# A change to a kernel

A Trainium2 kernel in raw Bass. Each change is traced through the code before it is run; then its result is given, and at the end why.

## The inputs

From the reference program:

~~~python
D_MODEL = 1024
BATCH = 1
SEQ = 512
DEPTH = 2
GRID_W = 64
CTX_LEN = 256
HEAD_DIM = 128
A_Q_HEADS = 4
A_KV_HEADS = 2
B_Q_HEADS = 4
B_KV_HEADS = 2
A_GROUP = A_Q_HEADS // A_KV_HEADS
B_GROUP = B_Q_HEADS // B_KV_HEADS
A_QW = A_Q_HEADS * HEAD_DIM
A_KVW = A_KV_HEADS * HEAD_DIM
B_QW = B_Q_HEADS * HEAD_DIM
B_KVW = B_KV_HEADS * HEAD_DIM
ATTN_SECTIONS = (A_QW, A_KVW, A_KVW, B_QW, B_KVW, B_KVW)
ATTN_IN = A_QW + 2 * A_KVW + B_QW + 2 * B_KVW
ATTN_MIX = A_QW + B_QW
ATTN_SCALE = HEAD_DIM ** -0.5
Q_BLOCK = 128
WINDOW = 128
ROPE_THETA = 10000.0
ROPE_AXIS_DIM = HEAD_DIM // 2
GLA_HEADS = 4
GLA_KEY_DIM = D_MODEL // 2
GLA_VAL_DIM = D_MODEL
GLA_DK = GLA_KEY_DIM // GLA_HEADS
GLA_DV = GLA_VAL_DIM // GLA_HEADS
GLA_IN = 2 * GLA_KEY_DIM + 2 * GLA_VAL_DIM
GLA_GATE_RANK = 16
GLA_GATE_NORM = 16.0
GLA_CHUNK = 64
D_FF = 2816
CONV_W = 3
N_ATTN_LAYERS = (DEPTH + 1) // 2
N_GLA_LAYERS = DEPTH // 2
DEEPNORM_ALPHA = (2 * DEPTH) ** 0.25
EPS = 1e-6
def setup_inputs(seed: int = 0) -> dict:
    key = jax.random.key(seed)
    ks = jax.random.split(key, 23)
    def nrm(k, shape, scale):
        return jax.random.normal(k, shape, jnp.float32) * scale
    d, f = D_MODEL, D_FF
    na, ng = N_ATTN_LAYERS, N_GLA_LAYERS
    return {
        'x': nrm(ks[0], (BATCH, SEQ, d), 1.0),
        'c': nrm(ks[1], (BATCH, d), 1.0),
        'ctx': nrm(ks[2], (BATCH, CTX_LEN, d), 1.0),
        'c_ctx': nrm(ks[3], (d,), 1.0),
        'ada_w': nrm(ks[4], (DEPTH, d, 6 * d), 0.5 * d ** -0.5),
        'ada_b': nrm(ks[5], (DEPTH, 6 * d), 0.01),
        'ln_g': 1.0 + nrm(ks[6], (DEPTH, 2, d), 0.02),
        'ln_b': nrm(ks[7], (DEPTH, 2, d), 0.02),
        'ffn_w_up': nrm(ks[8], (DEPTH, d, 2 * f), d ** -0.5),
        'ffn_conv_w': nrm(ks[9], (DEPTH, CONV_W, 2 * f), CONV_W ** -0.5),
        'ffn_conv_b': nrm(ks[10], (DEPTH, 2 * f), 0.01),
        'ffn_w_down': nrm(ks[11], (DEPTH, f, d), DEEPNORM_BETA * f ** -0.5),
        'attn_w_in': nrm(ks[12], (na, d, ATTN_IN), d ** -0.5),
        'attn_q_norm': 1.0 + nrm(ks[13], (na, HEAD_DIM), 0.02),
        'attn_k_norm': 1.0 + nrm(ks[14], (na, HEAD_DIM), 0.02),
        'attn_sink': nrm(ks[15], (na, B_Q_HEADS), 0.5),
        'attn_w_out': nrm(ks[16], (na, ATTN_MIX, d), DEEPNORM_BETA * ATTN_MIX ** -0.5),
        'gla_w_in': nrm(ks[17], (ng, d, GLA_IN), d ** -0.5),
        'gla_w_a1': nrm(ks[18], (ng, 2, d, GLA_GATE_RANK), d ** -0.5),
        'gla_w_a2': nrm(ks[19], (ng, 2, GLA_GATE_RANK, GLA_KEY_DIM), GLA_GATE_RANK ** -0.5),
        'gla_b_a': 1.0 + nrm(ks[20], (ng, 2, GLA_KEY_DIM), 0.5),
        'gla_head_norm': 1.0 + nrm(ks[21], (ng, GLA_DV), 0.02),
        'gla_w_out': nrm(ks[22], (ng, GLA_VAL_DIM, d), DEEPNORM_BETA * GLA_VAL_DIM ** -0.5),
    }
def setup_inputs(seed=0):
    import zlib
    import numpy as np
    out = dict(_drawn_inputs(seed))
    spreads = {}
    factors = {'ctx': 4.134,
     'c_ctx': 3.07,
     'ada_b': 8.0,
     'ffn_conv_b': 25.443,
     'attn_q_norm': 8.0,
     'attn_k_norm': 8.0,
     'attn_sink': 64.0,
     'gla_w_a1': 3.751,
     'gla_w_a2': 3.864,
     'gla_b_a': 3.005,
     'gla_head_norm': 46.752}
    for name, (base, spread) in spreads.items():
        noise = np.random.default_rng([zlib.crc32(name.encode()), seed]).standard_normal(out[name].shape)
        drawn = base * np.exp(spread * noise) if base else spread * noise
        out[name] = jnp.asarray(drawn.astype(out[name].dtype))
    for name, factor in factors.items():
        out[name] = (out[name] * factor).astype(out[name].dtype)
    return out
~~~

## The kernel

This version passes the check below. Parts that the changes do not touch are left out, as marked.

~~~python
from contextlib import ExitStack, nullcontext
import concourse.bass as bass
from concourse import mybir
FP32 = mybir.dt.float32
FP32R = mybir.dt.float32r
ALU = mybir.AluOpType
ACT = mybir.ActivationFunctionType
AX = mybir.AxisListType
P = 128
D_MODEL = 1024
KT = D_MODEL // P
LAT = 512
CTX = 256
TOK = LAT + CTX
# ... lines 15 to 20 left out
FT = D_FF // P
FF_GROUPS = (8, 8, 6)
# ... lines 23 to 28 stand in the diff
ALPHA = 4 ** 0.25
EPS = 1e-6
# ... lines 31 to 38 left out
N_FFN = 2 * FT + KT * len(FF_GROUPS)
S_GLA = S_FFN0 + N_FFN
S_GLA_Q = S_GLA + 1 + GLA_HEADS
S_GLA_V = S_GLA_Q + GLA_HEADS
S_GLA_OUT = S_GLA_V + KT
# ... lines 44 to 66 left out
class Order:
    def __init__(self, engine, sem):
        self.engine, self.sem, self.n, self.extra = engine, sem, 0, 0
    def mark(self, instruction):
        instruction.then_inc(self.sem, 1)
        self.n += 1
        return self.n + self.extra
    def wait(self, value=None):
        self.engine.wait_ge(self.sem, self.n + self.extra if value is None else value)
# ... lines 76 to 80 left out
def trunk(nc, x_in, vec_in, rep_in, slabs_in, gates_in, first_in, ada_in, rope_in, band_in, eye_in, a2_in, level_in, out):
    ctx = ExitStack()
    with ctx:
        top = [(nc.sbuf_base + 31) // 32 * 32]
        def place(name, shape, dtype=FP32, at=None):
# ... lines 86 to 102 left out
        w_hi = [place(f"w_hi{j}", [KT * P], FP32R) for j in range(2)]
        w_lo = [place(f"w_lo{j}", [KT * P], FP32R) for j in range(2)]
        ada_at = top[0]
# ... lines 106 to 111 left out
        cond_rep_at = top[0]
# ... lines 113 to 126 left out
        def scratch(at, *shapes, dtype=FP32):
            got = []
            for name, shape in shapes:
                size = 4
                for n in shape:
                    size *= n
                got.append(nc.alloc_sbuf_tensor_at(name, [P, *shape], dtype, offset=at))
                at += (size + 31) // 32 * 32
            assert at <= nc.sbuf_usable_end, (shapes, at, nc.sbuf_usable_end)
            return got, at
# ... lines 137 to 143 left out
        [junk_o], _ = scratch(free_at + 4 * 4 * TOK, ("junk_o", [KT * P]))
        [sum1, sum2, tmp, acc_g, acc_v, hid_f, sq_t], _ = scratch(
            free_at, ("sum1", [TOK]), ("sum2", [TOK]), ("tmp", [2, TOK]), ("acc_g", [TOK]), ("acc_v", [TOK]),
            ("hid_f", [TOK]), ("sq_t", [2, TOK]))
# ... lines 148 to 158 stand in the diff
        assert q_in_end <= cond_rep_at + 8 * KT * P
        [o_buf, fold1, fold2, pairs, o_g, key_sides], _ = scratch(
# ... lines 161 to 163 left out
        k_tok = nc.alloc_sbuf_tensor_at("k_tok", [P, 5, P], FP32, offset=raw_at)
# ... lines 165 to 179 left out
        pm = [ctx.enter_context(nc.psum_tensor(f"pm{j}", [P, 1024], FP32)) for j in range(4)]
        names = ["split_hi", "split_lo", "slab_done", "psum_free", "ada_done", "ada_taken", "rep_in", "rep_done", "rep_spread",
                 "vec_in", "const_in", "cond_done", "ones_done", "x_ready",
                 "hid_ready", "act_seq", "dve_seq", "pool_seq", "out_done", "ssq_done", "squared", "normed",
# ... lines 184 to 190 stand in the diff
                 "o_std", "o_rms", "o_scaled", "o_gated", "o_hi_done", "o_ready", "exp_sink",
                 "var_done", "std2", "less_mean", "mean_done", "rms_done", "spread", "r_done", "squared_h",
                 "gate_hi", "gate_lo", "gate_done", "gate_copied", "gate_open", "added", "sink_done", "low_v", "low_p", "ln_scaled", "stat_a", "mean_b", "stat_copied", "key_r"]
        sem = {n: ctx.enter_context(nc.semaphore(n)) for n in names}
# ... lines 195 to 212 left out
        def col(name, k=0, n=1):
            return vec[:, bass.ds(VEC[name] + k, n)]
# ... lines 215 to 226 left out
        def bank_of(src, tokens=TOK):
            return src[:, 0:LAT] if tokens == LAT else src.rearrange("p (a b) -> p a b", b=512)[:, :, 0:HALF]
        def tile_for(v, tokens=TOK):
            return v if tokens == LAT else v.rearrange("p (a b) -> p a b", b=HALF)
# ... lines 231 to 242 left out
        def state_sum(j):
            return (pm[1][:, 256 * j:256 * (j + 1)] if j < 4 else pm[2][:, 0:256])
# ... lines 245 to 247 left out
        def square_of(h):
# ... lines 249 to 258 stand in the diff
        gate_bank = pm[2][:, LAT:2 * LAT]
        def gate_raw(i):
            return raw[1 + i % 2]
        def gate_slot(i):
            return (i + 1) % 2
# ... lines 264 to 281 left out
        def growing(b, slots, right):
            m = 1 << b
            first, apart = slots
# ... lines 285 to 301 left out
        def _(sp):
# ... lines 303 to 369 left out
            for i in range(12, 17):
                for u in range(4):
                    slab_load(4 * i + u + S_FFN0, u)
# ... lines 373 to 379 stand in the diff
            slab_load(S_GLA_OUT - 1, 0)
            def gate_load(i):
                if i < 2:
                    sp.wait_ge(sem["split_lo"], S_GLA_OUT - 3 + i)
                else:
                    sp.wait_ge(sem["gate_lo"], i - 1)
                sp.dma_start(gate_raw(i)[:, :], gates_in[i]).then_inc(gate_in[i % 2], 16)
            gate_load(0)
            gate_load(1)
            sp.wait_ge(sem["ld_done"], 2 * GLA_HEADS)
            sp.dma_start(level_f[:, :, :], level_in).then_inc(sem["level_in"], 16)
            for i in range(2, KT):
                gate_load(i)
            for u in range(2):
                sp.wait_ge(sem["gate_lo"], KT - 1 + u)
# ... lines 395 to 401 stand in the diff
                    slab_load(4 * i + u, u)
            slab_load(N_SLABS - 1, (N_SLABS - 1) % 4)
            for n in range(KT):
                sp.wait_ge(sem["h_ready"], n + 1)
                sp.dma_start(out[:, n, :], h_res[:, n, 0:LAT]).then_inc(sem["out_done"], 16)
            sp.wait_ge(sem["out_done"], 16 * KT)
        @block.tensor
        def _(pe):
            def slab_high_first(base, u, hi, lo, tokens, tiles=KT, banks=2):
                s = base + u
                slot, out_p = s % 2, pm[s % 2] if banks == 2 else pm[u % 4]
                pe.wait_ge(sem["split_hi"], s + 1)
                pe.wait_ge(sem["psum_free"], s + 1 - banks)
# ... lines 415 to 424 left out
            def slab(base, i, u, hi, lo, tokens, tiles=KT, ready=None, value=0, banks=2):
                s = base + u + i * 4
                slot, out_p = (base + u) % 2, pm[(base + u) % 2] if banks == 2 else pm[u % 4]
                pe.wait_ge(sem["split_lo"], s + 1)
                if not (isinstance(s, int) and s < 2):
                    pe.wait_ge(sem["psum_free"], s + 1 - banks)
# ... lines 431 to 447 left out
                            pe.wait_ge(sem["psum_free"], base)
# ... lines 449 to 460 left out
            def first_modulated(base, c, tokens):
                out_of = (lambda slot: pm[slot ^ base % 2]) if base != S_GLA else (lambda slot: pm[slot])
                pe.wait_ge(sem["split_lo"], base + 2)
                pe.wait_ge(sem["psum_free"], base)
# ... lines 465 to 469 left out
                def low(slot, k):
# ... lines 471 to 554 left out
                        pe.wait_ge(sem["psum_free"], S_ATTN_V - 1)
                    if j == 0 and t == 4:
                        pe.wait_ge(sem["psum_free"], S_ATTN_V)
# ... lines 558 to 631 left out
            def first_down(s, tokens, tiles, hidden):
                def tile(j, k):
                    slot = (s + j) % 2
# ... lines 635 to 642 left out
                pe.wait_ge(sem["psum_free"], s - 3)
# ... lines 644 to 647 left out
                pe.wait_ge(sem["psum_free"], s - 2)
# ... lines 649 to 672 left out
            stats(1)
            def logits(j):
# ... lines 675 to 687 stand in the diff
                if n == 1:
                    slab_high_first(S_GLA, n + 1, x_hi, x_lo, TOK)
                elif n > 1:
                    slab(S_GLA, 0, n + 1, x_hi, x_lo, TOK if n < GLA_HEADS else LAT)
# ... lines 692 to 694 left out
            def value_slab(g, j):
                s = S_GLA_V + 4 * g + j
                slot = s % 2
                pe.wait_ge(sem["split_lo"], s + 1)
                for t in range(TOK // P):
                    if (g, j, t) == (0, 0, 0):
                        pe.wait_ge(sem["psum_free"], S_GLA_Q)
                    if (g, j, t) == (0, 0, 2):
                        pe.wait_ge(sem["psum_free"], S_GLA_V - 1)
# ... lines 704 to 712 stand in the diff
                        k = 2 * j + kk
                        for x, w in ((x_hi, w_hi), (x_hi, w_lo), (x_lo, w_hi)):
                            last = pe.matmul(value_bank(g, t), x[:, k, t * P:(t + 1) * P], w[slot][:, 4 * P * kk:4 * P * (kk + 1)],
                                             start=(k == 0 and x is x_hi and w is w_hi), stop=(k == KT - 1 and x is x_lo))
# ... lines 717 to 723 left out
            def turn_keys(q):
# ... lines 725 to 729 left out
                    pe.wait_ge(sem["s_done"], 5 * q)
                for j, c in enumerate(SCAN[q % 2]):
                    last = pe.transpose(turned_key(j), k_out[:, c * P:(c + 1) * P], eye[:, :])
                last.then_inc(sem["k_turned"], 1)
            def chunk_states(q):
# ... lines 735 to 743 stand in the diff
                    pe.wait_ge(sem["level_used"], n - 1)
                if lv == 1:
                    pe.wait_ge(sem["q_set"], h + 1)
                if lv > 1:
                    pe.wait_ge(sem["q_grown"], (GLA_LEVELS - 1) * h + lv - 1)
                    pe.wait_ge(sem["k_merged"], (GLA_LEVELS - 1) * h + lv - 1)
# ... lines 750 to 758 left out
                    pe.wait_ge(sem["s_done"], 10 * (h + 1))
# ... lines 760 to 780 left out
            def gate_tiles(step_):
                if step_ not in GATE_STEPS:
                    return
                i, first, end = GATE_STEPS[step_]
                if first == 0:
                    pe.wait_ge(sem["gate_lo"], i + 1)
                    if i >= 1:
                        pe.wait_ge(sem["gate_copied"], i)
                slot = gate_slot(i)
                for k in range(first, end):
                    for w, x in ((w_hi, x_hi), (w_hi, x_lo), (w_lo, x_hi)):
                        last = pe.matmul(gate_bank, w[slot][:, k * P:(k + 1) * P], x[:, k, 0:LAT],
                                         start=(k == 0 and w is w_hi and x is x_hi), stop=(k == KT - 1 and w is w_lo))
                if end == KT:
                    last.then_inc(sem["gate_done"], 1)
# ... lines 796 to 803 stand in the diff
                        head_output(h - 1, (2 * b - 2, 2 * b - 1))
# ... lines 805 to 808 left out
                    if b == 6:
                        if h >= 1:
                            head_sums(h - 1)
# ... lines 812 to 817 stand in the diff
                    head_sums(GLA_HEADS - 1)
            first_slabs(S_GLA_OUT, o_hi2, o_lo2, LAT, [(k, sem["o_ready"], k + 1) for k in range(KT)],
                        before=last_head)
            slab_high_first(S_GLA_OUT, 2, o_hi2, o_lo2, LAT)
# ... lines 822 to 827 left out
        def _(act):
            order = Order(act, sem["act_seq"])
            def split(s, slot):
                act.wait_ge(raw_in[slot % 4], 16 * (s // 4 + 1) if isinstance(s, int) else s)
                act.activation(w_hi[slot % 2][:, :], raw[slot % 4][:, :], ACT.Copy).then_inc(sem["split_hi"], 1)
            def step(base, i, u, evacuate, first=False, ahead=True, out=None):
                s = base + u + 4 * i
                act.wait_ge(sem["slab_done"], s + 1)
                src = pm[(base + u) % 2 if out is None else out]
                if first:
                    evacuate(s, i, u, src)
                nxt = base + u + 2
                if ahead and not (isinstance(s, int) and s + 2 >= N_SLABS):
                    act.wait_ge(raw_in[nxt % 4], 16 * (nxt // 4 + 1) + 16 * i)
                    act.activation(w_hi[nxt % 2][:, :], raw[nxt % 4][:, :], ACT.Copy).then_inc(sem["split_hi"], 1)
                if not first:
                    evacuate(s, i, u, src)
# ... lines 845 to 884 left out
                act.activation(tile_for(qkv[:, bass.ds(s, 1), :].rearrange("p a b -> p (a b)")), bank_of(src), ACT.Copy).then_inc(sem["psum_free"], 1)
# ... lines 886 to 904 left out
            act.sem_inc(sem["psum_free"], N_ATTN_IN - S_ATTN_V)
# ... lines 906 to 954 left out
                    last.then_inc(sem["psum_free"], 1)
# ... lines 956 to 986 left out
            def ffn(base, layer, tokens):
                s0 = base
                done = FT * layer
                for g, tiles in enumerate(FF_GROUPS):
                    for part in ([range(1), act.Fori(1, tiles // 2)] if g == 0 else [act.Fori(0, tiles // 2)]):
                      with nullcontext(0) if isinstance(part, range) else part as i:
                        for u in range(4):
                            def evacuate(s, i, u, src):
# ... lines 995 to 998 left out
                                act.wait_ge(sem["acc_free"], pair + 1)
# ... lines 1000 to 1003 left out
                                if u % 2 == 1:
                                    act.wait_ge(sem["psum_free"], s)
                                    act.activation(acc_g[:, 0:tokens], acc_g[:, 0:tokens], ACT.Silu).then_inc(
                                        sem["silu_done"], 1)
                                    act.wait_ge(sem["acc_free"], pair + 2)
                                    act.activation(hid_hi[:, bass.ds(2 * i + u // 2, 1), 0:tokens],
                                                   hid_f[:, 0:tokens].rearrange("p (a b) -> p a b", a=1), ACT.Copy).then_inc(sem["hid_split"], 1)
# ... lines 1011 to 1015 left out
                    s0 += KT
# ... lines 1017 to 1025 stand in the diff
                both_ways = (2 * h, 2 * h + 1)
                for j in both_ways:
                    act.wait_ge(sem["logit_done"], j + 1)
                    if j >= 2:
                        act.wait_ge(sem["ld_done"], j - 1)
                    act.activation(soft[:, j % 2, :], pm[2 + j % 2][:, 0:TOK], ACT.Abs, bias=col("b_a", j)).then_inc(
# ... lines 1032 to 1035 left out
                order.wait()
                for j in both_ways:
                    act.activation(soft[:, j % 2, :], soft[:, j % 2, :], ACT.Ln, bias=1.0).then_inc(sem["log_done"], 1)
            def take_query(s, i, u, src):
                act.activation(gla_q[:, u - 1 - GLA_HEADS, :], src[:, 0:LAT], ACT.Copy, scale=P ** -0.5).then_inc(sem["psum_free"], 1)
# ... lines 1041 to 1045 left out
            act.wait_ge(sem["ld_done"], 2 * GLA_HEADS)
# ... lines 1047 to 1058 left out
            def split_gate(i):
                act.wait_ge(gate_in[i % 2], 16 * (i // 2 + 1))
                if i >= 2:
                    act.wait_ge(sem["gate_done"], i - 1)
                act.activation(w_hi[gate_slot(i)][:, :], gate_raw(i)[:, :], ACT.Copy).then_inc(sem["gate_hi"], 1)
# ... lines 1064 to 1082 left out
            act.sem_inc(sem["psum_free"], 8)
# ... lines 1084 to 1099 left out
                    act.wait_ge(sem["s_prod"], q)
# ... lines 1101 to 1138 left out
            def output_std(h):
# ... lines 1140 to 1142 left out
                act.activation(head_std[:, :], head_bank, ACT.Sqrt, bias=col("eps"), scale=1.0 / (2 * P)).then_inc(
                    sem["o_std"], 1)
            def finish_head(h):
                for vt in range(2):
                    n = 2 * h + vt
                    act.wait_ge(sem["o_scaled"], n + 1)
                    if h >= GLA_HEADS // 2:
                        act.wait_ge(sem["gate_done"], KT)
                    act.activation(o_hi2[:, n, :], o_hi2.shaped(n, o_buf[:, vt, :]), ACT.Copy).then_inc(sem["o_hi_done"], 1)
            def copy_gate(step_):
                if step_ in GATE_READY:
                    i = GATE_READY[step_]
                    act.wait_ge(sem["gate_done"], i + 1)
# ... lines 1156 to 1163 stand in the diff
                    sem["gate_open"], 1)
            def block_copy(h, b):
# ... lines 1166 to 1175 left out
            for h in range(GLA_HEADS):
                for b in range(GLA_LEVELS):
                    if b > BLOCK_LEVEL:
                        block_copy(h, b - 1)
                    if b == 0 and h >= 1:
                        block_copy(h - 1, GLA_LEVELS - 1)
                    if b == 0:
                        diagonal(h)
                    if b == 1:
# ... lines 1185 to 1193 stand in the diff
                        if h >= 1:
# ... lines 1195 to 1203 left out
                    if b == GLA_LEVELS - 1:
                        keep_queries(h)
                        if h + 1 < GLA_HEADS:
# ... lines 1207 to 1219 stand in the diff
            finish_head(GLA_HEADS - 1)
            residual_phase(S_GLA_OUT, 1, G1, LAT, norm=2, after=1)
# ... lines 1222 to 1225 left out
        def _(dve):
            order = Order(dve, sem["dve_seq"])
            def rest(s, nxt, i=0):
                dve.wait_ge(sem["split_hi"], s + 1)
                dve.tensor_tensor(w_lo[nxt % 2][:, :], raw[nxt % 4][:, :], w_hi[nxt % 2][:, :].bitcast(FP32),
                                  ALU.subtract).then_inc(sem["split_lo"], 1)
            def step(base, i, u, evacuate=None, first=False, ahead=True, out=None):
                s = base + u + 4 * i
                src = pm[(base + u) % 2 if out is None else out]
                if first:
                    evacuate(s, i, u, src)
                if ahead and not (isinstance(s, int) and s + 2 >= N_SLABS):
                    rest(s + 2, base + u + 2)
                if evacuate is not None and not first:
                    evacuate(s, i, u, src)
            dve.memset(mean_w[:, :], 1.0 / D_MODEL).then_inc(sem["ones_done"], 1)
            dve.memset(ones[:, :], 1.0).then_inc(sem["ones_done"], 1)
            dve.memset(acc_g[:, 0:1], 0.0).then_inc(sem["acc_free"], 1)
# ... lines 1244 to 1302 left out
                dve.wait_ge(sem["psum_free"], h + 1)
# ... lines 1304 to 1389 left out
            def residual_phase(base, tokens, scale, norm=None, beside=None, per=0, after=None):
                first = done[0]
# ... lines 1392 to 1396 left out
                    dve.wait_ge(sem["psum_free"], s + 1)
# ... lines 1398 to 1407 left out
                if norm is not None:
                    for j in range(8):
                        step(base + j, 0, 0, lambda s, i, u, src, j=j: evacuate(s, 0, j, src),
                             first=norm is not None and j == 7)
# ... lines 1412 to 1482 left out
            def ffn(base, layer, tokens):
                s0 = base
                done = FT * layer
                for g, tiles in enumerate(FF_GROUPS):
# ... lines 1487 to 1492 left out
                    with nullcontext(0) if unrolled else dve.Fori(0, tiles // 2) as i0:
                      for i in range(tiles // 2) if unrolled else (i0,):
                        if not unrolled:
                            order.enter(i, 4 + per)
                        for u in range(4):
                            def evacuate(s, i, u, src):
# ... lines 1499 to 1516 left out
                                last.then_inc(sem["psum_free"], 1)
                                if u % 2 == 1:
                                    dve.wait_ge(sem["psum_free"], s + 1)
                                    dve.wait_ge(sem["silu_done"], pair + 1)
                                    dve.tensor_tensor(hid_f[:, 0:tokens], acc_g[:, 0:tokens], acc_v[:, 0:tokens],
                                                      ALU.mult).then_inc(sem["acc_free"], 1)
                                    dve.wait_ge(sem["hid_split"], pair + 1)
                                    dve.tensor_tensor(hid_lo[:, bass.ds(2 * i + u // 2, 1), 0:tokens].rearrange("p a b -> p (a b)"),
                                                      hid_f[:, 0:tokens],
                                                      hid_hi[:, bass.ds(2 * i + u // 2, 1), 0:tokens].rearrange("p a b -> p (a b)").bitcast(FP32),
                                                      ALU.subtract).then_inc(sem["hid_ready"], 1)
# ... lines 1528 to 1540 left out
            order.mark(dve.memset(restart[:, :], 1.0))
            order.wait()
            order.mark(dve.memset(chunks(restart[:, :])[:, :, 0:1], 0.0))
            def decays(j):
                z, h = j // GLA_HEADS, j % GLA_HEADS
# ... lines 1546 to 1553 stand in the diff
                order.mark(dve.tensor_tensor_scan(cum[:, 1 - z, h, :], restart[:, :], clipped[:, :], 0.0, ALU.mult, ALU.add))
                order.wait()
                last = dve.tensor_copy(chunk_sum[:, z, h, :].unsqueeze(2), chunks(cum[:, 1 - z, h, :])[:, :, P - 1:P])
                if z == 1:
                    order.mark(last)
# ... lines 1559 to 1565 stand in the diff
                    decays(n)
# ... lines 1567 to 1577 stand in the diff
                        dve.wait_ge(sem[used], (GLA_LEVELS - 1) * (h - 1) + 1)
                v = fold0[:, 0, :]
                inner = bass.AP(v.tensor, v.offset, [v.ap[0], [LAT + 1, 2], [P, LAT // P], [1, P - 1]])
                sums = cum[:, :, h, 0:LAT].rearrange("p s (n t) -> p s n t", t=P)
                dve.tensor_tensor(inner, sums[:, :, :, 1:P], sums[:, :, :, 0:P - 1], ALU.subtract)
                dve.tensor_copy(chunks(fold0[:, 1, :])[:, :, 0:1], sums[:, 1, :, 0:1])
                dve.scalar_tensor_tensor(chunks(fold0[:, 0, :])[:, :, P - 1:P], chunk_sum[:, 1, h, 0:LAT // P].unsqueeze(2), 16.0,
                                         sums[:, 0, :, P - 1:P], ALU.mult, ALU.subtract).then_inc(sem["step_raw"], 1)
# ... lines 1586 to 1616 left out
            def fade_queries(h):
                dve.wait_ge(sem["q_grown"], (GLA_LEVELS - 1) * (h + 1))
                dve.wait_ge(sem["folded"], (GLA_LEVELS - 1) * (h + 1))
                if h >= 1:
                    dve.wait_ge(sem["o_done"], h)
                to, _ = two_queries(False)
                own, other = growing(GLA_LEVELS - 1, (0, 3), 0)
# ... lines 1624 to 1634 stand in the diff
                    else:
                        dve.wait_ge(sem["s_done"], n)
                        c = SCAN[z][j]
                        dve.scalar_tensor_tensor(dst, state(z, STATE[z][j - 1]), decay[:, z, h, c:c + 1], src,
                                                 ALU.mult, ALU.add).then_inc(sem["s_done"], 1)
            def output_rms(h):
                dve.wait_ge(sem["o_std"], h + 1)
                dve.reciprocal(head_std[:, :], head_std[:, :]).then_inc(sem["o_rms"], 1)
# ... lines 1643 to 1656 left out
            def output_low(h):
                for vt in range(2):
                    n = 2 * h + vt
                    dve.wait_ge(sem["o_hi_done"], n + 1)
                    dve.tensor_tensor(o_lo2[:, n, :], o_lo2.shaped(n, o_buf[:, vt, :]), o_hi2[:, n, :].bitcast(FP32),
                                      ALU.subtract).then_inc(sem["o_ready"], 1)
# ... lines 1663 to 1672 left out
                                    chunks(level_bank(n))).then_inc(sem["level_used"], 1)
            dve.wait_ge(sem["split_lo"], S_GLA_OUT)
# ... lines 1675 to 1681 stand in the diff
            dve.wait_ge(sem["level_done"], 1)
            fade_keys(0)
            for h in range(GLA_HEADS):
# ... lines 1685 to 1694 stand in the diff
                        grow_keys(h, b)
# ... lines 1696 to 1704 stand in the diff
                        if h >= 2:
# ... lines 1706 to 1713 left out
                        fade_queries(h)
                    if b == 6 and h + 1 < GLA_HEADS:
# ... lines 1716 to 1724 stand in the diff
            output_rms(GLA_HEADS - 1)
# ... lines 1726 to 1733 left out
        def _(pool):
            order = Order(pool, sem["pool_seq"])
            def low_part(c, tokens):
                for kind, n in GPSIMD_ORDER:
                    if kind == "mod" and tokens == TOK:
# ... lines 1739 to 1741 left out
                        pool.tensor_scalar(mod_t[:, n % 4, LAT:TOK], h_res[:, n, LAT:TOK], fused[:, 0, n, 1:2], fused[:, 1, n, 1:2],
                                           ALU.mult, ALU.add).then_inc(sem["mod_c"], 1)
                    elif kind == "low":
# ... lines 1745 to 1748 left out
                        pool.tensor_tensor(x_lo[:, n, 0:tokens], mod_t[:, n % 4, 0:tokens], x_hi[:, n, 0:tokens].bitcast(FP32),
                                           ALU.subtract).then_inc(sem["low_p"], 1)
            for s in range(N_ATTN_IN):
                if s < 6:
                    pool.wait_ge(sem["psum_free"], s + 1)
# ... lines 1754 to 1756 left out
            def sums_phase(c, tokens):
                order.mark(pool.memset(sum2[:, 0:tokens], 0.0))
                order.wait()
                for n in range(KT - 1):
# ... lines 1761 to 1763 left out
                    pool.tensor_tensor(sum2[:, 0:tokens], sum2[:, 0:tokens], sq_t[:, n % 2, 0:tokens],
                                       ALU.add).then_inc(sem["summed"], 1)
            pool.wait_ge(sem["pv_copied"], len(UNITS))
            sums_phase(0, TOK)
# ... lines 1768 to 1774 stand in the diff
                        pool.wait_ge(sem["step_exp"], h + 1)
                    else:
                        pool.wait_ge(sem["folded"], n - 1)
                    if h == 0 and b == 3:
                        pool.wait_ge(sem["split_lo"], S_GLA_OUT)
                    if h >= 1:
                        if b < GLA_LEVELS - 1:
                            pool.wait_ge(sem["q_grown"], (GLA_LEVELS - 1) * (h - 1) + b + 1)
                            pool.wait_ge(sem["k_grown"], (GLA_LEVELS - 1) * (h - 1) + b + 1)
                        else:
                            pool.wait_ge(sem["q_done"], h)
# ... lines 1786 to 1791 stand in the diff
            sums_phase(3, LAT)
UNITS = []
def _units():
    heads = [("b", h) for h in range(N_HEADS)] + [("a", h) for h in range(N_HEADS)]
    for group, h in heads:
        kv = h // (N_HEADS // N_KV)
        for q0 in (0, P, LAT, 2 * P, 3 * P, LAT + P):
# ... lines 1799 to 1807 left out
            spans, at = [], 0
# ... lines 1809 to 1818 left out
def _slabs(attn_w_in, attn_w_out, gla_w_in, gla_w_a1, gla_w_out, ffn_w_up, ffn_w_down):
    import numpy as np
    def cut(w, n, rows=None):
# ... lines 1822 to 1827 left out
    def ffn(layer):
        got, first = [], 0
        for tiles in FF_GROUPS:
            for j in range(first, first + tiles):
                got += [cut(ffn_w_up[layer], j), cut(ffn_w_up[layer], FT + j)]
            got += [cut(ffn_w_down[layer], n, (first, first + tiles)) for n in range(KT)]
            first += tiles
# ... lines 1835 to 1841 stand in the diff
    return np.stack(got), np.stack([cut(gla_w_in[0], n) for n in range(16, 24)])
# ... lines 1843 to 1861 left out
def _arrays(np, x, c, ctx, c_ctx, ada_w, ada_b, ln_g, ln_b, ffn_w_up, ffn_conv_w, ffn_conv_b, ffn_w_down,
# ... lines 1863 to 1869 left out
        _columns(gla_b_a), _columns(gla_head_norm), np.full((P, 1), EPS, np.float32)], axis=1)
# ... lines 1871 to 1873 left out
    cond_rep = np.stack([c[0], c_ctx]).reshape(1, 2, D_MODEL)
# ... lines 1875 to 1880 stand in the diff
    freq = freq.astype(np.float32)
    angle = np.concatenate([(t // GRID_W).astype(np.float32)[:, None] * freq,
                            (t % GRID_W).astype(np.float32)[:, None] * freq], axis=-1).T
    rope = np.stack([np.concatenate([np.cos(angle)] * 2), np.concatenate([np.sin(angle), -np.sin(angle)])], axis=1)
    q, k = np.arange(P)[:, None], np.arange(3 * P)[None, :] - P
    band = np.where(np.abs(k - q) <= WINDOW, 0.0, MASKED)
    first, second = np.arange(P)[:, None], np.arange(P)[None, :]
# ... lines 1888 to 1898 left out
~~~

## The check

Each version is built for the chip and then run in the instruction-level simulator with its race detector on. The run must end, and the outputs must be finite and agree with the reference within bounds. A version can fail by a data race, a semaphore race, a deadlock, NaN or inf, wrong values, a read of memory that it has not written, or a refusal by the build. The simulator fills memory that was never written with NaN and refuses most reads of bytes that still belong to an earlier tile.

## Change 1, to the kernel above

~~~diff
--- before.py
+++ after.py
@@ -23,6 +23,7 @@
 CONV_W = 3
 GLA_HEADS = 4
 GLA_RANK = 16
+LOW_ROWS = 2 * GLA_RANK
 GLA_CHUNK = 128
 GLA_LEVELS = 7
 ATTN_SCALE = HEAD_DIM ** -0.5
@@ -148,11 +149,13 @@
         [mod_t], _ = scratch(free_at + 2 * 4 * TOK, ("mod_t", [4, TOK]))
         [junk_f], _ = scratch(free_at + 7 * 4 * TOK, ("junk_f", [KT * P]))
         [gla_v, cum], _ = scratch(hid_at, ("gla_v", [TOK // P, 8 * P]), ("cum", [2, GLA_HEADS, TOK]))
-        [a2, restart], _ = scratch(ada_at, ("a2", [2, GLA_HEADS * P]), ("restart", [TOK]))
+        [a2, restart], at = scratch(ada_at, ("a2", [2, GLA_HEADS * P]), ("restart", [TOK]))
+        [a2_parts], _ = scratch(at, ("a2_parts", [2, GLA_HEADS * P]), dtype=FP32R)
         [gla_g, faded], _ = scratch(ada_at, ("gla_g", [KT // 2, LAT]), ("faded", [4, LAT]))
         [gla_k, gla_q], gla_at = scratch(free_at, ("gla_k", [GLA_HEADS, TOK]), ("gla_q", [GLA_HEADS, LAT]))
         [soft], _ = scratch(gla_at, ("soft", [2, TOK]))
-        [clipped, low], _ = scratch(cond_rep_at, ("clipped", [TOK]), ("low", [TOK]))
+        [clipped], at = scratch(cond_rep_at, ("clipped", [TOK]))
+        [low_parts], _ = scratch(at, ("low_parts", [TOK]), dtype=FP32R)
         [k_out], k_out_end = scratch(cond_rep_at, ("k_out", [TOK]))
         level = nc.alloc_sbuf_tensor_at("level", [P, GLA_LEVELS, P], mybir.dt.uint8, offset=k_out_end)
         [q_in], q_in_end = scratch(k_out_end + GLA_LEVELS * P, ("q_in", [2, LAT]))
@@ -184,7 +187,7 @@
                  "roped", "rope_p", "attn_value", "v_copied", "value_made", "score_done", "shift_done", "exp_done",
                  "probs_done", "turned", "turn_copied", "pv_done", "pv_copied", "o_hi", "residual", "summed",
                  "stat_done", "h_ready", "mod_f", "mod_c", "x_hi_done", "centred", "std_done", "lin_done", "silu_done",
-                 "acc_free", "hid_split", "a2_in", "level_in", "level_done", "low_done", "logit_done",
+                 "acc_free", "hid_split", "a2_in", "level_in", "level_done", "low_done", "low_rounded", "a2_rounded", "a2_done", "clipped", "logit_done",
                  "abs_done", "log_done", "ld_done", "step_raw", "step_exp", "folded", "k_grown", "q_grown", "k_merged", "keys_set", "q_set", "q_kept", "gram_done",
                  "level_used", "q_done", "k_diff", "k_exp", "k_done", "k_turned",
                  "k_copied", "s_prod", "s_done", "decay_done", "o_done", "o_sq", "o_ssq",
@@ -249,10 +252,14 @@
             return o_buf if h < GLA_HEADS - 1 else faded[:, 0:2, :]
         GATE_STEPS = {}
         for h in range(GLA_HEADS):
-            spans = ((0, 6), (6, 7), (7, 8), (8, 10), (10, 12), (12, 14), (14, 16)) if h == 0 else (
-                (0, 3), (3, 6), (6, 8), (8, 11), (11, 13), (13, 15), (15, 16)) if h < GLA_HEADS - 1 else (
-                (0, 4), (4, 8), (8, 11), (11, 14), (14, 16))
-            for b, (k, end) in enumerate(spans):
+            spans = (
+                ((0, 4), (4, 5), (5, 7), (7, 8), (8, 12), (12, 13), (13, 16)) if h == 0 else
+                ((0, 3), None, None, None, (3, 8), (8, 12), (12, 16)) if h < GLA_HEADS - 1 else
+                ((0, 3), None, None, None, (3, 8), (8, 11), (11, 14), (14, 16)))
+            for b, span in enumerate(spans):
+                if span is None:
+                    continue
+                k, end = span
                 i = 2 * h + k // KT
                 GATE_STEPS[GLA_LEVELS * h + b] = (i, k % KT, (end - 1) % KT + 1)
         GATE_READY = {step_: i for step_, (i, _, end) in GATE_STEPS.items() if end == KT}
@@ -373,7 +380,7 @@
                     if u % 2 == 1 and 2 * i + u // 2 + 19 < ADA_TILES:
                         ada_load(2 * i + u // 2 + 19, 1 - u // 2)
             sp.wait_ge(sem["ada_taken"], ADA_TILES)
-            sp.dma_start(a2[0:2 * GLA_RANK, :, :], a2_in).then_inc(sem["a2_in"], 16)
+            sp.dma_start(a2[0:3 * LOW_ROWS, :, :], a2_in).then_inc(sem["a2_in"], 16)
             with sp.Fori(23, S_GLA_OUT // 4) as i:
                 for u in range(4):
                     slab_load(4 * i + u, u)
@@ -395,7 +402,7 @@
                 slab_load(S_GLA_OUT + u, 1 + u)
             sp.wait_ge(sem["gram_done"], LEVELS * GLA_HEADS)
             slab_load(S_GLA_OUT + 2, 3)
-            sp.wait_ge(sem["s_prod"], 2 * GLA_HEADS)
+            sp.wait_ge(sem["s_prod"], 5 * 2 * GLA_HEADS)
             sp.wait_ge(sem["q_done"], GLA_HEADS)
             with sp.Fori((S_GLA_OUT + 3) // 4, N_SLABS // 4) as i:
                 for u in range(4):
@@ -675,13 +682,13 @@
                 z, h = j // GLA_HEADS, j % GLA_HEADS
                 if j == 0:
                     pe.wait_ge(sem["low_done"], 1)
-                    pe.wait_ge(sem["a2_in"], 16)
+                    pe.wait_ge(sem["a2_done"], 1)
                     pe.wait_ge(sem["centred"], 2 * KT)
                 if j >= 2:
-                    pe.wait_ge(sem["ld_done"], j - 1)
+                    pe.wait_ge(sem["clipped"], j - 1)
                 for a, b in HALVES:
-                    last = pe.matmul(pm[2 + j % 2][:, a:b], a2[0:2 * GLA_RANK, z, h * P:(h + 1) * P],
-                                     low[0:2 * GLA_RANK, a:b], start=True, stop=True)
+                    last = pe.matmul(pm[2 + j % 2][:, a:b], a2_parts[0:3 * LOW_ROWS, z, h * P:(h + 1) * P],
+                                     low_parts[0:3 * LOW_ROWS, a:b], start=True, stop=True)
                 last.then_inc(sem["logit_done"], 1)
             first_modulated(S_GLA, 1, TOK)
             for n in range(2 * GLA_HEADS):
@@ -704,9 +711,9 @@
                     if (g, j, t) == (0, 0, 3):
                         pe.wait_ge(sem["psum_free"], S_GLA_V)
                     if (g, j, t) == (0, 0, 4):
-                        pe.wait_ge(sem["ld_done"], 2 * GLA_HEADS - 1)
+                        pe.wait_ge(sem["clipped"], 2 * GLA_HEADS - 1)
                     if (g, j, t) == (1, 0, 0):
-                        pe.wait_ge(sem["ld_done"], 2 * GLA_HEADS)
+                        pe.wait_ge(sem["clipped"], 2 * GLA_HEADS)
                     if (g, j) == (1, 0) and t >= 2:
                         pe.wait_ge(sem["v_copied"], TOK // P + (1, 4, 2, 3)[t - 2])
                     for kk in range(2):
@@ -735,9 +742,8 @@
                 h = q // 2
                 pe.wait_ge(sem["k_copied"], q + 1)
                 for j, c in enumerate(SCAN[q % 2]):
-                    last = pe.matmul(state_sum(j), k_tok[:, j, :], gla_v[:, c, 2 * h * P:2 * (h + 1) * P],
-                                     start=True, stop=True)
-                last.then_inc(sem["s_prod"], 1)
+                    pe.matmul(state_sum(j), k_tok[:, j, :], gla_v[:, c, 2 * h * P:2 * (h + 1) * P],
+                              start=True, stop=True).then_inc(sem["s_prod"], 1)
             def gram(h, lv):
                 n = LEVELS * h + lv
                 if n >= 2:
@@ -796,8 +802,11 @@
             gram(0, 0)
             for h in range(GLA_HEADS):
                 for b in range(GLA_LEVELS):
-                    gate_tiles(GLA_LEVELS * h + b)
+                    if h == 0 or b > 0:
+                        gate_tiles(GLA_LEVELS * h + b)
                     gram(h, b + 1)
+                    if h >= 1 and b == 0:
+                        gate_tiles(GLA_LEVELS * h)
                     if b == 0:
                         turn_keys(2 * h)
                     if h >= 1 and b in (1, 2):
@@ -812,6 +821,7 @@
                         chunk_states(2 * h + 1)
                         if h + 1 < GLA_HEADS:
                             gram(h + 1, 0)
+            gate_tiles(GLA_LEVELS * GLA_HEADS)
             head_output(GLA_HEADS - 1)
             def last_head(k):
                 if k == 2:
@@ -1017,9 +1027,12 @@
             ffn(S_FFN0, 0, TOK)
             norm_phase(1, TOK)
             def take_low(s, i, u, src):
-                act.activation(tile_for(low[0:2 * GLA_RANK, :]), bank_of(src[0:2 * GLA_RANK, :]), ACT.Copy).then_inc(sem["psum_free"], 1)
-                act.wait_ge(sem["psum_free"], s + 1)
-                act.sem_inc(sem["low_done"], 1)
+                act.activation(tile_for(low_parts[0:3 * LOW_ROWS, :]), bank_of(src[0:3 * LOW_ROWS, :]), ACT.Copy).then_inc(
+                    sem["low_rounded"], 1)
+                act.wait_ge(sem["low_done"], 1)
+                act.sem_inc(sem["psum_free"], 1)
+            act.wait_ge(sem["a2_in"], 16)
+            act.activation(a2_parts[0:3 * LOW_ROWS, :, :], a2[0:3 * LOW_ROWS, :, :], ACT.Copy).then_inc(sem["a2_rounded"], 1)
             def take_key(s, i, u, src):
                 act.activation(tile_for(gla_k[:, u - 1, :]), bank_of(src), ACT.Copy).then_inc(sem["psum_free"], 1)
             def softplus(h):
@@ -1156,8 +1169,9 @@
                     if i >= KT // 2:
                         act.wait_ge(sem["o_gated"], i - KT // 2 + 1)
                     act.activation(gla_g[:, i % 4, :], gate_bank, ACT.Copy).then_inc(sem["gate_copied"], 1)
-                    if i + 2 < KT:
-                        split_gate(i + 2)
+            def split_next(step_):
+                if step_ in GATE_READY and GATE_READY[step_] + 2 < KT:
+                    split_gate(GATE_READY[step_] + 2)
             def open_gate(h):
                 act.wait_ge(sem["gate_copied"], 2 * h + 2)
                 act.activation(open_tiles(h), open_tiles(h), ACT.Silu).then_inc(
@@ -1185,9 +1199,13 @@
                         copy_keys(2 * h)
                     if b == 5:
                         copy_keys(2 * h + 1)
+                    if b >= 4:
+                        copy_gate(GLA_LEVELS * h + b)
                     if b < GLA_LEVELS - 1:
                         merge_keys(h, b)
-                    copy_gate(GLA_LEVELS * h + b)
+                    if b < 4:
+                        copy_gate(GLA_LEVELS * h + b)
+                    split_next(GLA_LEVELS * h + b)
                     if b == 0:
                         if h >= 2:
                             output_std(h - 2)
@@ -1207,13 +1225,13 @@
                             set_keys(h + 1)
                     if b == 5 and h + 1 < GLA_HEADS:
                         key_decay(2 * h + 2)
-                    if h == GLA_HEADS - 1 and b == GLA_LEVELS - 1:
-                        for s in range(S_GLA_OUT, S_GLA_OUT + 2):
-                            act.wait_ge(sem["gate_done"], KT)
-                            split(s, s)
             block_copy(GLA_HEADS - 1, GLA_LEVELS - 1)
+            act.wait_ge(sem["gate_done"], KT)
+            split(S_GLA_OUT, S_GLA_OUT)
+            copy_gate(GLA_LEVELS * GLA_HEADS)
             output_std(GLA_HEADS - 2)
             open_gate(GLA_HEADS - 1)
+            split(S_GLA_OUT + 1, S_GLA_OUT + 1)
             square_output(GLA_HEADS - 1)
             finish_head(GLA_HEADS - 2)
             output_std(GLA_HEADS - 1)
@@ -1546,8 +1564,9 @@
                 dve.wait_ge(sem["abs_done"], j + 1)
                 if j >= 1:
                     dve.wait_ge(sem["ld_done"], j)
-                order.mark(dve.tensor_scalar(clipped[:, :], pm[2 + j % 2][:, 0:TOK], col("b_a", j), 0.0, ALU.add, ALU.min))
-                order.wait()
+                dve.tensor_scalar(clipped[:, :], pm[2 + j % 2][:, 0:TOK], col("b_a", j), 0.0, ALU.add, ALU.min).then_inc(
+                    sem["clipped"], 1)
+                dve.wait_ge(sem["clipped"], j + 1)
                 dve.wait_ge(sem["log_done"], j + 1)
                 order.mark(dve.tensor_tensor(clipped[:, :], clipped[:, :], soft[:, j % 2, :], ALU.subtract))
                 order.wait()
@@ -1559,7 +1578,16 @@
                     order.wait()
                     last = dve.tensor_tensor(cum[:, 1 - z, h, :], cum[:, 1 - z, h, :], clipped[:, :], ALU.subtract)
                 last.then_inc(sem["ld_done"], 1)
-            step(S_GLA, 0, 0)
+            dve.wait_ge(sem["a2_rounded"], 1)
+            hi_lo = slice(2 * LOW_ROWS, 3 * LOW_ROWS)
+            dve.tensor_tensor(a2_parts[hi_lo, :, :], a2[hi_lo, :, :], a2_parts[hi_lo, :, :].bitcast(FP32), ALU.subtract).then_inc(
+                sem["a2_done"], 1)
+            def lower_low(s, i, u, src):
+                rows = slice(LOW_ROWS, 2 * LOW_ROWS)
+                dve.wait_ge(sem["low_rounded"], 1)
+                dve.tensor_tensor(tile_for(low_parts[rows, :]), bank_of(src[rows, :]), tile_for(low_parts[rows, :]).bitcast(FP32),
+                                  ALU.subtract).then_inc(sem["low_done"], 1)
+            step(S_GLA, 0, 0, lower_low, first=True)
             for n in range(2 * GLA_HEADS):
                 step(S_GLA, 0, n + 1)
                 if n % 2 == 0:
@@ -1567,11 +1595,6 @@
                     decays(n + 1)
             for n in range(KT - 2):
                 step(S_GLA_V, n // 4, n % 4)
-            def lower_gate(i):
-                dve.wait_ge(sem["gate_hi"], i + 1)
-                slot = gate_slot(i)
-                dve.tensor_tensor(w_lo[slot][:, :], gate_raw(i)[:, :], w_hi[slot][:, :].bitcast(FP32), ALU.subtract).then_inc(
-                    sem["gate_lo"], 1)
             def step_raw(h):
                 if h >= 1:
                     for used in ("folded", "k_grown", "q_grown"):
@@ -1624,11 +1647,11 @@
                 dve.tensor_tensor(to, own, other, ALU.mult).then_inc(sem["q_done"], 1)
             def scan(q):
                 h, z = q // 2, q % 2
-                dve.wait_ge(sem["s_prod"], q + 1)
                 if h >= 1:
                     dve.wait_ge(sem["o_done"], h)
                 for j in range(5):
                     n = 5 * q + j
+                    dve.wait_ge(sem["s_prod"], n + 1)
                     dst, src = state(z, STATE[z][j]), state_sum(j)
                     if j == 0:
                         dve.tensor_copy(dst, src).then_inc(sem["s_done"], 1)
@@ -1675,7 +1698,6 @@
             dve.wait_ge(sem["decay_done"], 2)
             step_raw(0)
             set_queries(0)
-            lower_gate(0)
             grow_keys(0, 0)
             dve.wait_ge(sem["level_in"], 16)
             dve.tensor_copy(level[:, :, :], level_f[:, :, :]).then_inc(sem["level_done"], 1)
@@ -1685,10 +1707,6 @@
                 for b in range(GLA_LEVELS):
                     if b >= 1:
                         grow_queries(h, b - 1)
-                    if (h, b) == (0, 1):
-                        lower_gate(1)
-                    if GLA_LEVELS * h + b - 1 in GATE_READY and GATE_READY[GLA_LEVELS * h + b - 1] + 2 < KT:
-                        lower_gate(GATE_READY[GLA_LEVELS * h + b - 1] + 2)
                     if 1 <= b <= BLOCK_LEVEL:
                         masked_copy(h, b - 1)
                     if b < GLA_LEVELS - 1 and h + b > 0:
@@ -1696,9 +1714,9 @@
                     if b == 0:
                         if h >= 1:
                             scan(2 * h - 1)
-                        if h >= 2:
-                            output_rms(h - 2)
                     if h >= 2 and b == 1:
+                        output_rms(h - 2)
+                    if h >= 2 and b == 2:
                         scale_output(h - 2)
                     if b == 2:
                         fade_keys(2 * h + 1)
@@ -1716,9 +1734,9 @@
                         fade_keys(2 * h + 2)
                         set_queries(h + 1)
             scan(2 * GLA_HEADS - 1)
+            rest(S_GLA_OUT, S_GLA_OUT)
             output_rms(GLA_HEADS - 2)
-            for s in range(S_GLA_OUT, S_GLA_OUT + 2):
-                rest(s, s)
+            rest(S_GLA_OUT + 1, S_GLA_OUT + 1)
             scale_output(GLA_HEADS - 2)
             gate_output(GLA_HEADS - 1)
             output_low(GLA_HEADS - 2)
@@ -1768,7 +1786,13 @@
             low_part(0, TOK)
             sums_phase(1, TOK)
             low_part(1, TOK)
+            def lower_gate(i):
+                pool.wait_ge(sem["gate_hi"], i + 1)
+                slot = gate_slot(i)
+                pool.tensor_tensor(w_lo[slot][:, :], gate_raw(i)[:, :], w_hi[slot][:, :].bitcast(FP32), ALU.subtract).then_inc(
+                    sem["gate_lo"], 1)
             for h in range(GLA_HEADS):
+                lower_gate(2 * h)
                 for b in range(1, GLA_LEVELS):
                     n = (GLA_LEVELS - 1) * h + b
                     if b == 1:
@@ -1786,6 +1810,7 @@
                     two = folds[b - 1][:, :, :].rearrange("p s (n t) -> p s n t", t=2)
                     pool.tensor_tensor(folds[b][:, :, :].unsqueeze(3), two[:, :, :, 0:1], two[:, :, :, 1:2], ALU.mult).then_inc(
                         sem["folded"], 1)
+                lower_gate(2 * h + 1)
             pool.wait_ge(sem["o_ready"], KT)
             sums_phase(2, LAT)
             low_part(2, LAT)
@@ -1835,7 +1860,7 @@
         return got
     value_cols = np.concatenate([attn_w_in[0][:, n * P:(n + 1) * P] for n in ATTN_COLS[12:]], axis=1)
     got = [cut(attn_w_in[0], n) for n in ATTN_COLS[:12]] + values(value_cols) + [cut(attn_w_out[0], n) for n in range(KT)] + ffn(0)
-    rank = np.concatenate([gla_w_a1[0, 0], gla_w_a1[0, 1]], axis=1)
+    rank = np.concatenate([gla_w_a1[0, 0], gla_w_a1[0, 1]] * 3, axis=1)
     got += [cut(rank, 0)] + [cut(gla_w_in[0], n) for n in (*range(4, 8), *range(0, 4))]
     got += values(gla_w_in[0][:, 8 * P:12 * P]) + values(gla_w_in[0][:, 12 * P:16 * P])
     got += [cut(gla_w_out[0], n) for n in range(KT)] + ffn(1)
@@ -1875,6 +1900,7 @@
     a2 = np.zeros((2 * GLA_RANK, 2, GLA_HEADS * P), np.float32)
     for z in range(2):
         a2[z * GLA_RANK:(z + 1) * GLA_RANK, z] = gla_w_a2[0, z]
+    a2 = np.concatenate([a2] * 3)
     slabs, gates = _slabs(attn_w_in, attn_w_out, gla_w_in, gla_w_a1, gla_w_out, ffn_w_up, ffn_w_down)
     t = np.arange(LAT)
     freq = np.power(np.float32(ROPE_THETA), -np.arange(HEAD_DIM // 4, dtype=np.float32) * 2.0 / (HEAD_DIM // 2))
~~~

### Trace

1. Hunks in order.
- `LOW_ROWS = 32`.
- `a2_parts` (FP32R, after `restart`) and `low_parts` (FP32R, after `clipped`) appear; `low` goes.
- Semaphores `low_rounded`, `a2_rounded`, `a2_done`, `clipped` are added.
- `GATE_STEPS` gets new spans, some `None`, one at step 28.
- The a2 DMA takes 96 rows.
- SP waits `s_prod` 40 in place of 8.
- `logits` reads the parts and waits `a2_done` and `clipped`; `value_slab` waits `clipped`.
- `chunk_states` increments `s_prod` on every matmul.
- PE moves `gate_tiles` and adds `gate_tiles(28)`.
- ACT: `take_low` is rewritten, `a2_parts` is rounded, `split_next` is separated, `copy_gate` moves, and the tail splits move.
- DVE: `clipped` increments are added, `a2_parts` and `low_parts` get low parts, `lower_gate` leaves, `scan` waits per matmul, and `output_rms`, `scale_output`, `rest` move.
- Pool takes `lower_gate`.
- Host: rank and a2 are tripled.

2. Is the three-part product right? After rounding, rows 64:96 of `a2_parts` become a2 minus its rounding. `low_parts` rows 32:64 become the remainder of the low projection, and rows 64:96 keep its high part. The sum over 96 rows is hi·hi + hi·lo + lo·hi. The host `* 3` puts the same 32 columns at 0, 32 and 64, so `src[0:96]` holds three copies. Arithmetic closes.

3. Are the new operands legal? `lower_low` has one PSUM input and one SBUF input, both from partition 32. The `a2` subtraction has both SBUF inputs from partition 64, one quadrant. Pool `lower_gate` touches only SBUF. The matmul contracts 96 partitions from 0, both operands FP32R, written as FP32R by ACT and DVE.

4. Who fills the parts first? ACT waits `a2_in` 16, writes all of `a2_parts[0:96]`, then `a2_rounded`; DVE waits 1, overwrites rows 64:96, then `a2_done`; PE waits it. The SP load follows `ada_taken`, which orders the old ada bytes. `a2_parts` occupies bytes 7168 to 11264 of the `ada_at` area, under the tail of `gla_g` and the start of `faded`. DVE reaches `faded` only after `abs_done` 8, hence after the last logits; ACT writes `gla_g` after those logits too.

5. Can `take_low` hang? ACT signals `low_rounded`, then waits `low_done`. DVE has `first=True`, so `lower_low` comes before `rest`, which would wait for a split. ACT's split needs nothing from DVE's low step. `act.sem_inc(sem["psum_free"], 1)` follows the wait, so both readers of pm[0] are finished (S_GLA = 92, slot 0, on both engines). No cycle.

6. Is `clipped` enough to free a logits bank? For j=2, PE waits `clipped` 1. DVE decay 0 waited `abs_done` 1 before its own read, so both readers of pm[2] are done. For j=7, `clipped` 6 covers j=5. The value waits of 7 and 8 cover pm[2] and pm[3]. Ordered.

7. Gate steps: completion falls at steps 3, 6, 11, 13, 18, 20, 25, 28 for i=0..7. At step 4, PE needs `gate_lo` 2; Pool gives it after head 0's folds, which need only `step_exp` 1 and already met slab counts. At step 7 it needs `gate_lo` 3: ACT splits gate 2 at step 3 after `gate_done` 1, and Pool lowers it before head 1's folds. At step 12, `gate_lo` 4 follows head 1's folds, whose last wait is `q_done` 1. At step 26, `gate_lo` 8 follows head 3's folds and `q_done` 3. Step 28 starts at k=6 and waits for nothing. No cycle appears in the printed waits.

8. Weight slots: `split_gate(i)` waits `gate_done` i-1, and Pool waits `gate_hi` i+1, so `w_lo` inherits that order. SP reloads a gate's raw slot only after `gate_lo`, by which time ACT and Pool have both read it. In the tail ACT waits `gate_done` 8 before `split(S_GLA_OUT, ...)`; the DVE rests wait `split_hi`. These hold.

9. `s_prod` now rises by five per scan, yet ACT still has `act.wait_ge(sem["s_prod"], q)`. For q=1 this passes after the first matmul of scan 0, so does ACT overwrite `k_tok` under the other four? `turn_keys` contains `pe.wait_ge(sem["s_done"], 5 * q)`, whose guard is left out. If it covers q=1, all five products are consumed before the transposes that ACT's copy depends on. The copy's other waits are also left out, so no fault is claimed here.

10. `scan` needs the same care. Before, DVE waited for all five products. Now j=0 waits `s_prod` 5q+1 and runs `dve.tensor_copy(dst, src)` with `src = state_sum(0)`. `state_sum(j)` is `pm[1][:, 256 * j:256 * (j + 1)]`. At 4 bytes, j=0 occupies bytes 0 to 1023 and j=1 bytes 1024 to 2047 of the same 2 KiB bank, on all 128 partitions. Likewise j=2 and j=3 share the second bank of pm[1]. Only j=4 is alone, in pm[2].

11. Does anything hold PE back between j=0 and j=1? `chunk_states` waits `k_copied` once, then issues five matmuls without a wait. For q=0, s_prod=1 releases DVE exactly when matmul 1 follows on PE into bank 0. DVE waits `o_done` only for h>=1, a signal of an earlier head. At j=2, s_prod=3 releases a DVE read of bank 1 while matmul 3 writes it. The last trip, q=7, has the same structure with s_prod 36 and 38.

12. Is disjointness of columns enough? The Trainium skill's PSUM page says a TensorE write and a VectorE read of one bank and quadrant collide even at disjoint columns, that hardware does not arbitrate, and that guards must go by bank. Completion of matmul j gives no order against matmul j+1, so no line closes this.

13. Remaining: `output_rms` and `scale_output` move one step later in the same DVE order. For `output_std` and `output_rms` the handshake is unchanged. The `o_gated` wait in `copy_gate` falls later than before for i=4..7.

14. Ranking: the low-rank and gate rework closes where visible; the stale ACT count is probably covered. The unordered PE write and DVE read of one PSUM bank in `scan` recurs for every q, with PE and DVE released together. The forecast is a PSUM bank conflict. The doubt is whether DVE is late enough on every scan, or the detector compares only bytes.

Verdict before the run: it fails with a data race (chance of passing: 36 in 100).

### Result

The version failed with a data race.

~~~text
PsumBankConflict: PSUM bank conflict (core 0): DVE READ(pm1) and the earlier PE WRITE(pm1) both use PSUM bank 2, partitions 0-31, and nothing orders them: the earlier instruction is PE instruction #5684 and engine DVE is only synchronized with PE instructions through #5683.
Prior Instruction I-5395 :  PE Matmult out=[dt.float32@pm1_set+256:[[1024, 128], [1, 256]]] in=[dt.float32@gla_v_106_set+5120:[[6144, 128], [1, 256]], dt.float32@k_tok_128_set+128:[[640, 128], [1, 128]]] start_tensor_calc=True stop_tensor_calc=True tile_size=(128, 128) tile_position=(0, 0)  update:S[s_prod]++1
Current Instruction I-12208 : DVE TensorCopy wait:S[s_prod]>=1 out=[dt.float32@h_res_49_set+2816:[[6144, 128], [1, 256]]] in=[dt.float32@pm1_set:[[1024, 128], [1, 256]]]  update:S[s_done]++1
~~~

## Trying a fix

Step 10 found it: DVE I-12208, released by `s_prod` 1, reads pm1 while PE #5684 (I-5395) writes columns 256 onward, bank 2. One repair is to count both products of a bank before either read: 2, 2, 4, 4, 5. ACT's stale `q` (step 9) likewise becomes `5 * q`.

~~~diff
--- before.py
+++ after.py
@@ -1111,5 +1111,5 @@
                     act.wait_ge(sem["split_lo"], S_GLA_OUT)
                 else:
-                    act.wait_ge(sem["s_prod"], q)
+                    act.wait_ge(sem["s_prod"], 5 * q)
                 act.activation(k_tok[:, 0:4, :], pm[2][:, 0:4 * P].rearrange("p (a b) -> p a b", b=P), ACT.Copy)
                 act.activation(k_tok[:, 4, :], turned_key(4), ACT.Copy).then_inc(sem["k_copied"], 1)
@@ -1652,5 +1652,5 @@
                 for j in range(5):
                     n = 5 * q + j
-                    dve.wait_ge(sem["s_prod"], n + 1)
+                    dve.wait_ge(sem["s_prod"], 5 * q + (2, 2, 4, 4, 5)[j])
                     dst, src = state(z, STATE[z][j]), state_sum(j)
                     if j == 0:
~~~

Each read now follows every product of its scan in that bank, while PE's remaining products go to other banks. All counts stay within `5 * q + 5`, which `chunk_states` reaches without waiting for `scan`, so no new cycle appears. ACT's `5 * q` restores the old meaning of whole scans. The first failure may hide another in the moved gate copies, output stages or low-rank parts, since several waits there are left out; passing is still the likelier outcome. Chance of passing: 77 in 100.

The patched version passed the check.

The run confirms that the order by bank passes; the patched version was not run on a chip. The patch cures the fault and keeps one increment per matmul. In `scan` it gives up only the overlap of a bank's first read with its second product. The edit to `5 * q` was not tested alone, and whether ACT's old count could do harm rests on left-out lines, the guard and the copy's other waits.

## Why change 1 failed

The deciding rule is that PSUM is guarded by bank and quadrant, not by address; it comes from the Trainium skill's PSUM page and the message bears it out. Before the change a single increment on the fifth matmul, with one wait for `q + 1`, held every read until the whole scan's products were done. By that page a chip raises `PSUM_COLLISION` if the accesses overlap, and the reader mostly gets wrong data.

The trace in hindsight. The forecast was right, and steps 10 to 12 decided it. The message names the j=0 and j=1 pair; the j=2 and j=3 pair is likely the same fault, not run. One detail of step 13 is false, without bearing on the failure: the `o_gated` wait falls later for i=4, 6 and 7 (steps 16, 22 and 25 become 18, 25 and 28), but gate 5 completes at step 20 in both versions and its wait stays where it was. Step 9 rested on a guard left out around `pe.wait_ge(sem["s_done"], 5 * q)` and left ACT's count open; the patched version counts whole scans there again, so the run does not settle whether the stale count was covered. The result settles step 14's doubt about the detector: it objects by bank, not by bytes.

To carry over. When one completion signal for several matmuls is split so that a reader can start earlier, work out which outputs share a 2 KiB PSUM bank and a 32-partition quadrant, and order each read there against every matmul that writes there: release the reader after the last of them, or hold the next matmul until the read is done.
